# A change to a kernel

A Trainium2 kernel in raw Bass. Each change is traced through the code before it is run; then its result is given, and at the end why.

## The inputs

From the reference program:

~~~python
D_MODEL = 1024
BATCH = 1
SEQ = 2048
DEPTH = 2
DEC_BATCH = 8
DEC_SEQ = 1
PAST_LEN = 16384
PAGE_SIZE = 128
N_EVEN = (DEPTH + 1) // 2
N_ODD = DEPTH // 2
RMS_EPS = 1e-6
NORM_EPS = 1e-5
RET_HEADS = 4
RET_DK = D_MODEL // RET_HEADS // 2
RET_DV = D_MODEL // RET_HEADS
RET_QK_WIDTH = RET_HEADS * RET_DK
RET_V_WIDTH = RET_HEADS * RET_DV
RET_CHUNK = 128
ROPE_BASE = 10000.0
S5_GROUP = 16
S5_WIDTH = D_MODEL
S5_GROUPS = S5_WIDTH // S5_GROUP
S5_STATE = 64
S5_DT_MIN = 1e-3
S5_DT_MAX = 1e-1
HG_HEAD_DIM = 128
HG_WIDTH = D_MODEL
HG_HEADS = HG_WIDTH // HG_HEAD_DIM
HG_CHUNK = 64
MIX0_WIDTH = RET_V_WIDTH + S5_WIDTH
IN0_WIDTH = 2 * RET_QK_WIDTH + 2 * RET_V_WIDTH + 2 * S5_WIDTH
SPLIT0 = (RET_QK_WIDTH, 2 * RET_QK_WIDTH, 2 * RET_QK_WIDTH + RET_V_WIDTH,
          2 * RET_QK_WIDTH + 2 * RET_V_WIDTH, 2 * RET_QK_WIDTH + 2 * RET_V_WIDTH + S5_WIDTH)
IN1_WIDTH = 4 * HG_WIDTH
kernel_name = "retnet_s5_hgrn2_hybrid_step"
~~~

The reference program's inputs, by name, type and shape:

~~~text
x_prompt: float32 [1, 2048, 1024]
x_sample: float32 [8, 1, 1024]
state_ret: float32 [1, 8, 4, 128, 256]
state_s5_re: float32 [1, 8, 64, 64]
state_s5_im: float32 [1, 8, 64, 64]
state_hgrn: float32 [1, 8, 8, 128, 128]
norm_w: float32 [2, 1024]
final_norm_w: float32 [1024]
w_in0: float32 [1, 1024, 5120]
ret_gn_w: float32 [1, 1024]
s5_lam_re: float32 [1, 64, 64]
s5_lam_im: float32 [1, 64, 64]
s5_log_dt: float32 [1, 64]
s5_b_re: float32 [1, 64, 64, 16]
s5_b_im: float32 [1, 64, 64, 16]
s5_c_re: float32 [1, 64, 16, 64]
s5_c_im: float32 [1, 64, 16, 64]
s5_d: float32 [1, 1024]
s5_glu_w: float32 [1, 1024, 1024]
s5_glu_b: float32 [1, 1024]
w_out0: float32 [1, 2048, 1024]
w_in1: float32 [1, 1024, 4096]
hg_lower_bounds: float32 [2, 1024]
hg_norm_w: float32 [1, 1024]
w_out1: float32 [1, 1024, 1024]
~~~

## The kernel

This version passes the check below. Parts that the changes do not touch are left out, as marked.

~~~python
from contextlib import ExitStack, contextmanager
import concourse.bass as bass
from concourse import mybir
F32 = mybir.dt.float32
F32R = mybir.dt.float32r
ACT = mybir.ActivationFunctionType
ALU = mybir.AluOpType
P = 128
D = 1024
KD = D // P
T = 2048
NT = T // P
# ... lines 13 to 18 left out
RH, HH = 4, 8
# ... lines 20 to 27 left out
NTH = NT // 2
# ... lines 29 to 68 left out
def project(nc, tag, prelude, src, weights, n_strips, dst, consts, glu=None):
    with ExitStack() as ctx:
# ... lines 71 to 79 left out
        if norm:
# ... lines 81 to 84 left out
            stat = [sb(f"stat{i}", [P, 3]) for i in range(2)]
            eps = sb("eps", [P, 1])
        out_flat = [sb(f"out{i}", [P, 2 * L8 * YCH])[:] for i in range(2)]
        if glu:
            bias = sb("bias", [P, KD])
# ... lines 90 to 118 left out
        def _(sp):
# ... lines 120 to 124 left out
            if glu:
                sp.dma_start(bias[:], glu["bias"]).then_inc(const_ld, 16)
# ... lines 127 to 172 left out
        def _(act):
# ... lines 174 to 177 left out
            def square(t, i, par, n=P):
                act.wait_ge(x_ld[par], i * 16 + 16)
                act.wait_ge(tp_done, t + 1)
                act.activation(xn[par][0:n, :], xt[par][0:n, :], ACT.Square, scale=D ** -0.5,
                               accum_out=stat[par][0:n, 0:1]).then_inc(sq_done, 1)
                act.wait_ge(sq_done, t + 1)
                act.activation(stat[par][0:n, 1:2], stat[par][0:n, 0:1], ACT.Sqrt, bias=eps[0:n, :])\
# ... lines 185 to 215 left out
            if glu:
                act.wait_ge(const_ld, 16)
                with act.Fori(0, n_strips // 2) as i:
                    for par in range(2):
# ... lines 220 to 222 left out
                        for b, c0, n in BLOCKS:
# ... lines 224 to 226 left out
                            act.activation(sig[b % 2][:, 0:n], psum[:, bank_of(b), 0:n], ACT.Sigmoid,
                                           bias=bias[:, bass.ds(s, 1)]).then_inc(ev_done, 1)
# ... lines 229 to 239 left out
        def _(dve):
            def normalise(t, i, par, n=P):
                dve.wait_ge(rms_done, t + 1)
                dve.reciprocal(stat[par][0:n, 2:3], stat[par][0:n, 1:2]).then_inc(rstd_done, 1)
                dve.wait_ge(rstd_done, t + 1)
                dve.scalar_tensor_tensor(out=xn[par][0:n, :], in0=xt[par][0:n, :],
                                         scalar=stat[par][0:n, 2:3], in1=wrow[0:n, :],
# ... lines 247 to 252 left out
            if norm:
                dve.memset(eps[:], RMS_EPS).then_inc(eps_set, 1)
# ... lines 255 to 353 left out
def project_s5(nc, a, x_in, z, y_dram, out_p, out_s):
# ... lines 355 to 360 left out
    with ExitStack() as ctx:
# ... lines 362 to 376 left out
        stat = [sb(f"stat{i}", [P, 3]) for i in range(2)]
        eps = sb("eps", [P, 1])
# ... lines 379 to 570 left out
        def _(act):
# ... lines 572 to 578 left out
            def square(hf, t, tile, n):
# ... lines 580 to 583 left out
                act.activation(xn[par][0:n, :], xt[par][0:n, :], ACT.Square, scale=D ** -0.5,
                               accum_out=stat[par][0:n, 0:1]).then_inc(sq_done, 1)
                act.wait_ge(sq_done, no + 1)
                act.activation(stat[par][0:n, 1:2], stat[par][0:n, 0:1], ACT.Sqrt, bias=eps[0:n, :])\
# ... lines 588 to 660 left out
            act.activation(dt_[:], log_dt[:], ACT.Exp).then_inc(dt_done, 1)
            act.wait_ge(chain, 1)
            act.activation(mag[:], t0[:], ACT.Exp).then_inc(mag_done, 1)
# ... lines 664 to 675 left out
        def _(dve):
            def normalise(hf, t, tile, n):
                no, par = no_of(hf, t), no_of(hf, t) % 2
                dve.wait_ge(rms_done, no + 1)
                dve.reciprocal(stat[par][0:n, 2:3], stat[par][0:n, 1:2]).then_inc(rstd_done, 1)
                dve.wait_ge(rstd_done, no + 1)
                dve.scalar_tensor_tensor(out=xn[par][0:n, :], in0=xt[par][0:n, :],
                                         scalar=stat[par][0:n, 2:3], in1=wrow[0:n, :],
# ... lines 684 to 697 left out
            dve.memset(eps[:], RMS_EPS).then_inc(eps_set, 1)
# ... lines 699 to 739 left out
            link(dve.reciprocal(rden[:], den[:]))
# ... lines 741 to 994 left out
def combine(nc, tag, mix, n_k, w_out, x_in, x_out, final_w=None):
    with ExitStack() as ctx:
# ... lines 997 to 1006 left out
        if final_w is not None:
            wrow = sb("wrow", [P, D])
            stat = [sb(f"stat{i}", [P, 3]) for i in range(2)]
            eps = sb("eps", [P, 1])
# ... lines 1011 to 1027 left out
        def _(sp):
            if final_w is not None:
# ... lines 1030 to 1080 left out
        def _(dve):
            if final_w is not None:
                dve.memset(eps[:], RMS_EPS).then_inc(eps_set, 1)
# ... lines 1084 to 1088 left out
            if final_w is not None:
                dve.wait_ge(const_ld, 16)
            def tile(t, i, par, n):
# ... lines 1092 to 1096 left out
                if final_w is not None:
                    dve.wait_ge(rms_done, t + 1)
                    dve.reciprocal(stat[par][0:n, 2:3], stat[par][0:n, 1:2]).then_inc(rstd_done, 1)
                    dve.wait_ge(rstd_done, t + 1)
                    dve.scalar_tensor_tensor(out=xo[par][0:n, :], in0=xo[par][0:n, :],
                                             scalar=stat[par][0:n, 2:3], in1=wrow[0:n, :],
# ... lines 1103 to 1105 left out
        def _(act):
# ... lines 1107 to 1114 left out
            if final_w is not None:
# ... lines 1116 to 1120 left out
            def finish(t, i, par, n=P):
                act.wait_ge(sum_done, t + 3)
                if final_w is not None:
                    act.activation(sq[par][0:n, :], xo[par][0:n, :], ACT.Square, scale=D ** -0.5,
                                   accum_out=stat[par][0:n, 0:1]).then_inc(sq_done, 1)
                    act.wait_ge(sq_done, t + 1)
                    act.activation(stat[par][0:n, 1:2], stat[par][0:n, 0:1], ACT.Sqrt, bias=eps[0:n, :])\
# ... lines 1128 to 1146 left out
def retention(nc, a, z, mix, out_p, out_s):
    gammas = [1.0 - 2.0 ** (-5.0 - h) for h in range(RH)]
    with ExitStack() as ctx:
# ... lines 1150 to 1170 left out
        eps = sb("eps", [P, 1])
# ... lines 1172 to 1277 left out
        def _(act):
# ... lines 1279 to 1285 left out
            def deviation(t, par, n):
                act.wait_ge(mv_done, t + 1)
                act.activation(std[par][0:n, :], mv[par][0:n, :, 1], ACT.Sqrt, bias=eps[0:n, :]).then_inc(std_done, 1)
# ... lines 1289 to 1304 left out
        def _(dve):
            dve.memset(eps[:], NORM_EPS)
# ... lines 1307 to 1325 left out
            def norm_o(t, par, n):
                dve.wait_ge(std_done, t + 1)
                dve.reciprocal(rstd[par][0:n, :], std[par][0:n, :]).then_inc(rstd_done, 1)
# ... lines 1329 to 1469 left out
def project_hgrn(nc, a, x_in, z, mix, out_p, out_s, x_out):
# ... lines 1471 to 1474 left out
    H4, NG1, N_P1 = HH // 2, 4 * (HH // 2), 4 * HH
    N_HG = 4 * NTH
    BEGIN = NG1 + 2
    N_CONST = 6
    with ExitStack() as ctx:
# ... lines 1480 to 1486 left out
        xt, xn, stat = two("xt", [P, D]), two("xn", [P, D]), two("stat", [P, 3])
        out_buf = two("out", [P, COLS[0]])
        ident, wrow, eps = sb("ident", [P, P]), sb("wrow", [P, D]), sb("eps", [P, 1])
# ... lines 1490 to 1494 left out
        k_in, gate, cum, decay, q_ref, q_dec, k_dec, mixed = (two(n, [P, H4, P]) for n in (
            "k_in", "gate", "cum", "decay", "q_ref", "q_dec", "k_dec", "mixed"))
        k_ref = two("k_ref", [P, NSUB, H4, P])
        i_nat, k_nat, score, o_nat, square, log_f = (sb(n, [P, H4, P]) for n in (
            "i_nat", "k_nat", "score", "o_nat", "square", "log_f"))
        state = sb("state", [P, HH, P])
        mean_sq, o_rms, o_rstd = (two(n, [P, HH]) for n in ("mean_sq", "o_rms", "o_rstd"))
# ... lines 1502 to 1526 left out
        names = ("chain", "eb_done", "low_done", "act_done", "fa_done", "f_done", "k_in_done", "gate_done", "ln_done",
                 "cum_done", "rel_done", "expk_done", "expq_done", "kdec_done", "kref_done", "qref_done", "qdec_done",
                 "it_mm", "i_done", "kt_mm", "k_done", "sc_mm", "sc_done", "o_mm", "st_mm", "state_done", "osq_done",
                 "orms_done", "orstd_done", "o_done", "ot_mm", "mix_done")
        (chain, eb_done, low_done, act_done, fa_done, f_done, k_in_done, gate_done, ln_done, cum_done, rel_done,
         expk_done, expq_done, kdec_done, kref_done, qref_done, qdec_done, it_mm, i_done, kt_mm, k_done, sc_mm, sc_done,
         o_mm, st_mm, state_done, osq_done, orms_done, orstd_done, o_done, ot_mm, mix_done) = (sem(n) for n in names)
# ... lines 1534 to 1537 left out
        names = ("wo_hi_done", "wo_lo_done", "m_hi_done", "m_lo_done", "mm_done", "sum_done", "ysq_done", "yrms_done",
                 "yrstd_done", "y_done")
        (wo_hi_done, wo_lo_done, m_hi_done, m_lo_done, mm_done, sum_done, ysq_done, yrms_done, yrstd_done,
         y_done) = (sem(n) for n in names)
        N_STRIPS = 2 * N_P1
        N_STEPS = N_HG + 2
        OWN, OWN_END, OUT = 10, 20, 25
# ... lines 1545 to 1559 left out
        def heads(n):
            hg = n // NTH % 2
            return slice(H4 * hg, H4 * (hg + 1))
# ... lines 1563 to 1571 left out
        def out_tile(k):
            return k - OUT if 0 <= k - OUT < N_OUT else None
        def out_no(c):
            return (NT, NS) if c == NT else (c, P)
        block = ctx.enter_context(nc.Block())
        @block.sync
        def _(sp):
# ... lines 1579 to 1635 left out
            def load_mixed(c):
                tile, n = out_no(c)
# ... lines 1638 to 1648 left out
            def store_out(c):
                tile, n = out_no(c)
                sp.wait_ge(y_done, c + 1)
                sp.dma_start(x_out["x"][tile, :, :] if n == P else x_out["s"], xo[c % 2][0:n, :]).then_inc(y_st[c % 2], 16)
            for k in range(OUT + N_OUT):
# ... lines 1654 to 1656 left out
                for e in range(2):
                    if slot(k, e) is not None:
# ... lines 1659 to 1661 left out
                    if e == 0 and k + 1 < N_HG:
                        load_raw(k + 1)
                    if e == 0 and 0 <= k - 3 < N_HG:
                        store_mix(k - 3)
                    if e == 1:
# ... lines 1667 to 1671 left out
                        if own_head(k - 2) is not None:
                            store_own(k - 2 - OWN)
                        if own_head(k - 3) is not None and k - 3 - OWN + 4 < HH:
# ... lines 1675 to 1694 left out
                    if e == 1 and out_tile(k) is not None and out_tile(k) + 2 < N_OUT:
                        if out_tile(k) + 2 == NT:
                            sp.wait_ge(d_stored, 16)
                        load_mixed(out_tile(k) + 2)
                    if e == 0 and out_tile(k - 1) is not None:
                        store_out(out_tile(k - 1))
                if k == N_STEPS:
                    sp.wait_ge(state_done, N_HG + 1)
# ... lines 1703 to 1708 left out
        def _(pool):
# ... lines 1710 to 1728 left out
            def queries(n):
# ... lines 1730 to 1734 left out
                pool.tensor_tensor(q_dec[par][:], decay[par][:], raw[par][:, 0:H4, :], ALU.mult).then_inc(qdec_done, 1)
                if n >= 2:
                    pool.wait_ge(mix_done, n - 1)
                pool.tensor_tensor(gate[par][:], raw[par][:, 3 * H4:4 * H4, :], bcast(head_w[:, heads(n)], 2, P),
# ... lines 1739 to 1751 left out
            def split_mixed(c):
                n = out_no(c)[1]
# ... lines 1754 to 1761 left out
            split(0)
            for g in range(BEGIN):
                split(g + 1)
            for k in range(OUT + N_OUT):
                for e in range(2):
                    if slot(k, e) is not None and slot(k, e) + 1 < N_STRIPS:
                        split(slot(k, e) + 1)
                    if k < N_HG:
                        (keys, queries)[e](k)
                    if k == OWN - 1 and e == 0:
                        own_gates()
                if k == LAST_STRIP:
                    pool.wait_ge(blk_done, blocks_to(N_STRIPS))
                    for r in range(KD):
                        pool.wait_ge(wo_ld[r % 4], 16 * (r // 4 + 1))
                        pool.tensor_copy(wo_hi[:, r, :], wo_raw[r % 4]).then_inc(wo_hi_done, 1)
                        if r < 2:
                            split_mixed(r)
                elif out_tile(k) is not None and out_tile(k) + 2 < N_OUT:
                    split_mixed(out_tile(k) + 2)
        @block.scalar
        def _(act):
            def square_x(hf, t, tile, n):
                no, par = no_of(hf, t), no_of(hf, t) % 2
                act.wait_ge(x_ld[par], 16 * (no // 2 + 1))
                if no >= 2:
                    act.wait_ge(tp_done, no - 1)
                act.activation(xn[par][0:n, :], xt[par][0:n, :], ACT.Square, scale=D ** -0.5,
                               accum_out=stat[par][0:n, 0:1]).then_inc(sq_done, 1)
                act.wait_ge(sq_done, no + 1)
                act.activation(stat[par][0:n, 1:2], stat[par][0:n, 0:1], ACT.Sqrt, bias=eps[0:n, :])\
                    .then_inc(rms_done, 1)
            def high(hf, t, tile, n):
                no, par = no_of(hf, t), no_of(hf, t) % 2
                act.wait_ge(tp_done, no + 1)
                if hf:
                    act.wait_ge(blk_done, blocks_to(N_P1 - 1) + (t * P + n - 1) // 344 + 1)
                act.activation(h_hi[:, :, t * P:t * P + n], tp_view(hf, par, n), ACT.Copy).then_inc(hi_done, 1)
            def prelude(hf):
                tiles = tiles_of(hf)
                square_x(hf, *tiles[0])
                for front, back in zip(tiles[1:], tiles):
                    square_x(hf, *front)
                    high(hf, *back)
                high(hf, *tiles[-1])
            def log_gates(n, with_own=False):
                par = n % 2
                act.wait_ge(ld[par], 16 * (n // 2 + 1))
                for s in (0, 3 * H4):
                    r = raw[par][:, s:s + H4, :]
                    act.activation(r, r, ACT.Silu)
                if with_own:
                    act.wait_ge(d_ld, 16)
                    act.activation(own_q, own_q, ACT.Silu)
                    act.activation(own_g, own_g, ACT.Silu)
                r = raw[par][:, H4:2 * H4, :]
                act.activation(r, r, ACT.Sigmoid).then_inc(act_done, 1)
                if with_own:
                    act.activation(own_f, own_f, ACT.Sigmoid).then_inc(dgate_done, 1)
                act.wait_ge(act_done, n + 1)
                if n:
                    act.wait_ge(cum_done, n)
                for h in range(H4):
                    at = heads(n).start + h
                    ins = act.activation(log_f[:, h, :], raw[par][:, H4 + h, :], ACT.Ln,
                                         scale=one_less[:, at:at + 1], bias=low[:, at:at + 1])
                ins.then_inc(ln_done, 1)
            def values(n):
                act.wait_ge(it_mm, n + 1)
                if n:
                    act.wait_ge(st_mm, n)
                act.activation(i_nat[:], ps_turn, ACT.Copy).then_inc(i_done, 1)
            def turned_keys(n):
                act.wait_ge(kt_mm, n + 1)
                act.activation(k_nat[:], ps_s, ACT.Copy).then_inc(k_done, 1)
            def square_o(n):
                par = n % 2
                act.wait_ge(o_mm, n + 1)
                for h in range(H4):
                    ins = act.activation(square[:, h, :], ps_o[:, h, :], ACT.Square, scale=P ** -0.5,
# ... lines 1842 to 1848 stand in the diff
                act.activation(k_dec[par][:], k_dec[par][:], ACT.Exp).then_inc(expk_done, 1)
                act.activation(decay[par][:], cum[par][:], ACT.Exp)
                act.wait_ge(rel_done, n * PIECES + 2)
                act.activation(q_ref[par][:], q_ref[par][:], ACT.Exp).then_inc(expq_done, 1)
                for j in range(NSUB):
                    k = k_ref[par][:, j, :, 0:SUB * (j + 1)]
                    act.wait_ge(rel_done, n * PIECES + (j + 3))
                    act.activation(k, k, ACT.Exp).then_inc(expk_done, 1)
            act.wait_ge(eps_set, 1)
            act.wait_ge(chain, 2)
            act.activation(e_b[:], bounds[:], ACT.Exp).then_inc(eb_done, 1)
            prelude(0)
            act.wait_ge(low_done, 1)
            log_gates(0)
            def square_own():
                act.wait_ge(o_copied, HH)
                for h in range(HH):
                    ins = act.activation(square[0:NS, h % H4, :], o_all[:, h, :], ACT.Square, scale=P ** -0.5,
                                         accum_out=d_sq[:, h:h + 1])
                    if h % H4 == H4 - 1:
                        ins.then_inc(dsq_done, 1)
                        act.wait_ge(dsq_done, h // H4 + 1)
                act.activation(d_rms[:], d_sq[:], ACT.Sqrt, bias=eps[0:NS, :]).then_inc(drms_done, 1)
            def square_out(c):
                par, n = c % 2, out_no(c)[1]
                act.wait_ge(sum_done, c + 1)
                if c == 0:
                    act.wait_ge(wo_lo_done, KD)
# ... lines 1877 to 1883 stand in the diff
                if 0 <= k - 1 < N_HG:
                    values(k - 1)
                if k == OWN_END:
                    square_own()
                if 0 <= k - 2 < N_HG:
# ... lines 1889 to 1894 stand in the diff
                    turned_keys(k - 1)
                if k + 1 < N_HG:
                    log_gates(k + 1, k == OWN - 2)
        @block.vector
        def _(dve):
            def normalise(hf, t, tile, n):
                no, par = no_of(hf, t), no_of(hf, t) % 2
                dve.wait_ge(rms_done, no + 1)
                dve.reciprocal(stat[par][0:n, 2:3], stat[par][0:n, 1:2]).then_inc(rstd_done, 1)
                dve.wait_ge(rstd_done, no + 1)
                dve.scalar_tensor_tensor(out=xn[par][0:n, :], in0=xt[par][0:n, :],
                                         scalar=stat[par][0:n, 2:3], in1=wrow[0:n, :],
                                         op0=ALU.mult, op1=ALU.mult).then_inc(xn_done, 1)
            def lower(hf, t, tile, n):
                no, par = no_of(hf, t), no_of(hf, t) % 2
                dve.wait_ge(hi_done, no + 1)
                cols = slice(t * P, t * P + n)
                dve.tensor_tensor(h_lo[:, :, cols], tp_view(hf, par, n), h_hi[:, :, cols].bitcast(F32),
                                  ALU.subtract).then_inc(lo_done, 1)
            def prelude(hf):
                tiles = tiles_of(hf)
                normalise(hf, *tiles[0])
                for front, back in zip(tiles[1:], tiles):
                    normalise(hf, *front)
                    lower(hf, *back)
                lower(hf, *tiles[-1])
            def evict(g, blocks):
                if g is None:
                    return
                hf, par = half_of(g), g % 2
                for b, (c0, n) in enumerate(HBLOCKS[hf]):
                    if b not in blocks:
                        continue
                    if b == 0 and g >= 2:
                        dve.wait_ge(stored[par], store_count(g))
                    dve.wait_ge(blk_done, blocks_to(g) + b + 1)
                    dve.tensor_copy(out_buf[par][:, c0:c0 + n], ps[:, b, 0:n])\
                        .then_inc(ev_done, 1)
            links = [0]
            def link(ins):
                links[0] += 1
                ins.then_inc(chain, 1)
                dve.wait_ge(chain, links[0])
            def sum_logs(n):
                par = n % 2
                dve.wait_ge(act_done, n + 1)
                if n >= 2:
                    dve.wait_ge(kref_done, n - 1)
                dve.scalar_tensor_tensor(out=k_in[par][:], in0=raw[par][:, H4:2 * H4, :], scalar=1.0,
                                         in1=bcast(less_one[:, heads(n)], 2, P), op0=ALU.subtract, op1=ALU.mult)\
                    .then_inc(k_in_done, 1)
                dve.wait_ge(ln_done, n + 1)
                for h in range(H4):
                    ins = dve.tensor_tensor_scan(cum[par][:, h, :], ones[:], log_f[:, h, :], 0.0,
                                                 ALU.mult, ALU.add)
                ins.then_inc(cum_done, 1)
            def relative(n):
                par = n % 2
                c = cum[par]
                dve.wait_ge(cum_done, n + 1)
                if n >= 2:
                    dve.wait_ge(kt_mm, n - 1)
                    dve.wait_ge(sc_mm, n - 1)
                dve.tensor_tensor(k_dec[par][:], bcast(c[:, :, P - 1], 2, P), c[:], ALU.subtract)\
                    .then_inc(rel_done, 1)
                split = c[:].rearrange("p h (j s) -> p (h j) s", s=SUB)
                dve.tensor_tensor(q_ref[par][:].rearrange("p h (j s) -> p (h j) s", s=SUB), split,
                                  bcast(split[:, :, MID], 2, SUB), ALU.subtract).then_inc(rel_done, 1)
                for j in range(NSUB):
                    m = SUB * (j + 1)
                    dve.tensor_tensor(k_ref[par][:, j, :, 0:m], bcast(c[:, :, SUB * j + MID], 2, m),
                                      c[:, :, 0:m], ALU.subtract).then_inc(rel_done, 1)
            def take_state(n):
                dve.wait_ge(st_mm, n + 1)
                for h in range(H4):
                    at = heads(n).start + h
                    ins = dve.scalar_tensor_tensor(out=state[:, at, :], in0=state[:, at, :],
                                                   scalar=decay[n % 2][:, h, P - 1:P], in1=ps_s[:, h, :],
                                                   op0=ALU.mult, op1=ALU.add)
# ... lines 1974 to 1981 stand in the diff
                dve.tensor_tensor(o_nat[:], ps_o, bcast(o_rstd[par][:, 0:H4], 2, P), ALU.mult).then_inc(o_done, 1)
            def mask_scores(n):
                dve.wait_ge(sc_mm, n + 1)
                if n:
                    dve.wait_ge(o_mm, n)
                dve.tensor_tensor(score[:], ps_score, bcast(causal[:], 1, H4), ALU.mult).then_inc(sc_done, 1)
            def mix_o(n):
                par = n % 2
                dve.wait_ge(ot_mm, n + 1)
                dve.wait_ge(gate_done, n + 1)
                if n >= 2:
                    dve.wait_ge(mix_st[par], 16 * (n // 2))
                dve.tensor_tensor(mixed[par][:], ps_turn, gate[par][:], ALU.mult).then_inc(mix_done, 1)
            def queries(n):
                par = n % 2
                dve.wait_ge(expq_done, n + 1)
                dve.tensor_tensor(q_ref[par][:], q_ref[par][:], raw[par][:, 0:H4, :], ALU.mult).then_inc(qref_done, 1)
            dve.memset(eps[:], RMS_EPS).then_inc(eps_set, 1)
            dve.wait_ge(const_ld, 16 * N_CONST)
            link(dve.tensor_tensor(top[:], bounds[:, 0], bounds[:, 1], ALU.max))
            link(dve.tensor_tensor(bounds[:], bounds[:], bcast(top[:], 1, 2), ALU.subtract))
            prelude(0)
            dve.wait_ge(eb_done, 1)
            link(dve.tensor_tensor(tot[:], e_b[:, 0], e_b[:, 1], ALU.add))
            link(dve.reciprocal(rtot[:], tot[:]))
            link(dve.tensor_tensor(e_b[:], e_b[:], bcast(rtot[:], 1, 2), ALU.mult))
            link(dve.tensor_tensor(low[:], e_b[:, 0], e_b[:, 1], ALU.add))
            link(dve.tensor_tensor(low[:], low[:], e_b[:, 0], ALU.subtract))
            link(dve.tensor_scalar(less_one[:], low[:], -1.0, None, ALU.add))
            dve.tensor_scalar(one_less[:], low[:], -1.0, 1.0, ALU.mult, ALU.add).then_inc(low_done, 1)
            for par in range(2):
                dve.memset(k_ref[par][:], 0.0)
            dve.memset(ones[:], 1.0)
            dve.memset(state[:], 0.0).then_inc(state_done, 1)
            dve.wait_ge(state_done, 1)
            for g in range(BEGIN):
                evict(g, (0, 1, 2))
            sum_logs(0)
            def own_queries():
                dve.wait_ge(dk_done, 1)
                for hg in range(2):
                    ins = dve.tensor_tensor(q_own[:, H4 * hg:H4 * (hg + 1)], bcast(own_q[:, hg], 2, NS),
                                            bcast(eye8[:], 1, H4), ALU.mult)
                ins.then_inc(qown_done, 1)
            def own_keys(h):
                dve.wait_ge(own_mm, h + 1)
                if h:
                    dve.wait_ge(kv_mm, 2 * h)
                dve.tensor_copy(i_own[:], ps_own[0:NS, 0, :])
                dve.tensor_tensor(k_own, bcast(ps_own[0:NS, 1, :], 1, NS), bcast(ident[0:NS, 0:NS], 2, P), ALU.mult)\
                    .then_inc(own_done, 1)
                s = s_state[h % 4]
                dve.wait_ge(s_ld[h % 4], 16 * (h // 4 + 1))
                dve.tensor_tensor(s, s, bcast(own_f[:, h // H4, h % H4, :], 2, P), ALU.mult).then_inc(dec_done, 1)
            def add_own(h, c):
                s = s_state[h % 4][:, 4 * c:4 * c + 4, :]
                dve.wait_ge(dec_done, h + 1)
                dve.wait_ge(kv_mm, 2 * h + c + 1)
                dve.tensor_tensor(s, s, ps_kv, ALU.add).then_inc(kv_done, 1)
            def copy_own(h):
                dve.wait_ge(s_read, h + 1)
                dve.tensor_copy(o_all[:, h, :], ps_own[0:NS, 2, :]).then_inc(o_copied, 1)
            def norm_own():
                dve.wait_ge(drms_done, 1)
                dve.reciprocal(d_rstd[:], d_rms[:]).then_inc(drstd_done, 1)
                dve.wait_ge(drstd_done, 1)
                dve.tensor_tensor(o_all[:], o_all[:], bcast(d_rstd[:], 2, P), ALU.mult).then_inc(do_done, 1)
            def mix_own():
                dve.wait_ge(dt_mm, 1)
                dve.tensor_tensor(mixed_d, ps[:, 2, 0:HH * NS].rearrange("p (h n) -> p h n", n=NS), gate_d, ALU.mult)\
                    .then_inc(dmix_done, 1)
            def add_out(c):
                par, n = c % 2, out_no(c)[1]
                dve.wait_ge(mm_done, c + 1)
                dve.wait_ge(xi_ld[par], 16 * (c // 2 + 1))
                if c >= 2:
                    dve.wait_ge(y_st[par], 16 * (c // 2))
                dve.tensor_tensor(xo[par][0:n, :], ps[0:n, 2 * par:2 * par + 2, :].rearrange("p h c -> p (h c)"),
# ... lines 2060 to 2067 stand in the diff
                dve.scalar_tensor_tensor(out=xo[par][0:n, :], in0=xo[par][0:n, :], scalar=stat[par][0:n, 2:3],
                                         in1=wrow[0:n, :], op0=ALU.mult, op1=ALU.mult).then_inc(y_done, 1)
            for k in range(OUT + N_OUT + 1):
                if k == BEFORE_B:
                    prelude(1)
                if 0 <= k - 2 < N_HG:
                    take_state(k - 2)
                if k < N_HG:
                    relative(k)
                if 0 <= k - 2 < N_HG:
                    norm_o(k - 2)
                if own_head(k - 1) is not None:
                    add_own(k - 1 - OWN, 0)
                if own_head(k - 2) is not None:
                    copy_own(k - 2 - OWN)
                if k == OWN_END:
                    norm_own()
                if out_tile(k - 1) is not None:
                    add_out(k - 1 - OUT)
                evict(slot(k, 0), (0, 1, 2))
                if 0 <= k - 1 < N_HG:
                    mask_scores(k - 1)
                if 0 <= k - 2 < N_HG:
                    mix_o(k - 2)
                if k < N_HG:
                    queries(k)
                if k == OWN - 1:
                    own_queries()
                if own_head(k - 1) is not None:
                    add_own(k - 1 - OWN, 1)
                if own_head(k) is not None:
                    own_keys(k - OWN)
                if k == OWN_END:
                    mix_own()
                evict(slot(k, 1), (0, 1))
                if k + 1 < N_HG:
                    sum_logs(k + 1)
                evict(slot(k, 1), (2,))
                if k == LAST_STRIP:
                    for r in range(KD):
                        dve.wait_ge(wo_hi_done, r + 1)
                        dve.tensor_tensor(wo_lo[:, r, :], wo_raw[r % 4], wo_hi[:, r, :].bitcast(F32), ALU.subtract)\
                            .then_inc(wo_lo_done, 1)
                if out_tile(k - 1) is not None:
                    norm_out(k - 1 - OUT)
        @block.tensor
        def _(pe):
            pe.wait_ge(const_ld, 16 * N_CONST)
            def prelude(hf):
                if hf:
                    pe.wait_ge(ev_done, blocks_to(N_P1))
                for t, _, n in tiles_of(hf):
                    no, par = no_of(hf, t), no_of(hf, t) % 2
                    pe.wait_ge(xn_done, no + 1)
                    if hf == 0 and no >= 2:
                        pe.wait_ge(lo_done, no - 1)
                    if hf and t:
                        pe.wait_ge(lo_done, no)
                    for k in range(KD):
                        ins = pe.transpose(tp_view(hf, par, n)[:, k, :], xn[par][0:n, k * P:(k + 1) * P],
                                           ident[0:n, 0:n])
                    ins.then_inc(tp_done, 1)
            def strip(g):
                if g is None:
                    return
                hf, s, par = half_of(g), g % N_P1, g % 2
                pe.wait_ge(w_lo_done, g + 1)
                for b, (c0, n) in enumerate(HBLOCKS[hf]):
                    if s == 0:
                        pe.wait_ge(lo_done, min(no_of(hf, (c0 + n + P - 1) // P), no_of(hf, len(tiles_of(hf)))))
                    before = blocks_to(g - 1) + b + 1 if g else 0
                    if before:
                        pe.wait_ge(ev_done, before)
                    bank = ps[:, b, 0:n]
                    for k in range(KD):
                        for j, (wv, h) in enumerate(((w_hi, h_hi), (w_hi, h_lo), (w_lo, h_hi))):
                            ins = pe.matmul(bank, wv[par][:, k, :], h[:, k, c0:c0 + n],
                                            start=(k == 0 and j == 0), stop=(k == KD - 1 and j == 2))
                    ins.then_inc(blk_done, 1)
            def turn_k(n):
                pe.wait_ge(kdec_done, n + 1)
                pe.wait_ge(state_done, n + 1)
                for s in range(H4):
                    ins = pe.transpose(ps_s[:, s, :], k_dec[n % 2][:, s, :], ident[:])
                ins.then_inc(kt_mm, 1)
            def scores(n):
                par = n % 2
                pe.wait_ge(kref_done, n + 1)
                pe.wait_ge(qref_done, n + 1)
                if n:
                    pe.wait_ge(sc_done, n)
                for h in range(H4):
                    for j in range(NSUB):
                        cols = slice(j * SUB, (j + 1) * SUB)
                        ins = pe.matmul(ps_score[:, h, cols], k_ref[par][:, j, h, :], q_ref[par][:, h, cols],
                                        start=True, stop=True)
                ins.then_inc(sc_mm, 1)
            def turn_o(n):
                pe.wait_ge(i_done, min(n + 2, N_HG))
                pe.wait_ge(o_done, n + 1)
                for s in range(H4):
                    ins = pe.transpose(ps_turn[:, s, :], o_nat[:, s, :], ident[:])
                ins.then_inc(ot_mm, 1)
            def outputs(n):
# ... lines 2172 to 2179 left out
                for h in range(H4):
# ... lines 2181 to 2184 left out
                for h in range(H4):
                    ins = pe.matmul(ps_s[:, h, :], k_nat[:, h, :], i_nat[:, h, :], start=True, stop=True)
                ins.then_inc(st_mm, 1)
            def turn_i(n):
# ... lines 2189 to 2194 left out
                for s in range(H4):
                    ins = pe.transpose(ps_turn[:, s, :], raw[par][:, 2 * H4 + s, :], ident[:])
                ins.then_inc(it_mm, 1)
            def turn_own(h):
# ... lines 2199 to 2205 left out
                pe.transpose(ps_own[0:NS, 0, :], own_i[:, h // H4, h % H4, :], ident[:])
# ... lines 2207 to 2228 left out
            def out_part(c, half):
                par, n = c % 2, out_no(c)[1]
# ... lines 2231 to 2249 left out
            for k in range(OUT + N_OUT):
# ... lines 2251 to 2253 left out
                if out_tile(k) is not None:
                    out_part(k - OUT, 0)
                if 0 <= k - 1 < N_HG:
                    turn_k(k - 1)
                    scores(k - 1)
                if 0 <= k - 2 < N_HG:
                    turn_o(k - 2)
                if own_head(k - 1) is not None:
                    own_states(k - 1 - OWN, 1)
                if own_head(k) is not None:
# ... lines 2264 to 2267 left out
                if out_tile(k) is not None:
                    out_part(k - OUT, 1)
                if 0 <= k - 1 < N_HG:
                    outputs(k - 1)
                if own_head(k) is not None:
                    own_states(k - OWN, 0)
                if own_head(k - 1) is not None:
                    own_outputs(k - 1 - OWN)
                if k < N_HG:
                    turn_i(k)
def program(nc, a, o):
# ... lines 2279 to 2290 left out
    project(nc, "pg", "y5", {"y": y5.rearrange("h (k p) l c -> k p h (l c)", p=P)}, a["glu_w"], KD,
            {"z": m0["z"], "zs": m0["zs"], "first": KD}, consts,
            glu={"bias": a["glu_b"], "z": z0["z"], "zs": z0["zs"], "gate0": 24})
# ... lines 2294 to 2327 left out
def tables():
# ... lines 2329 to 2338 left out
    scale = P ** -0.5
    mask = np.where(diff >= 0, np.exp(log_gamma[:, None, None] * np.maximum(diff, 0)) * scale, 0.0)
    return {
# ... lines 2342 to 2345 left out
        "k_decay": (np.exp(log_gamma[:, None] * (P - 1.0 - i)) * scale).T.astype(f),
# ... lines 2347 to 2369 left out
~~~

## The check

Each version is built for the chip and then run in the instruction-level simulator with its race detector on. The run must end, and the outputs must be finite and agree with the reference within bounds. A version can fail by a data race, a semaphore race, a deadlock, NaN or inf, wrong values, a read of memory that it has not written, or a refusal by the build. The simulator fills memory that was never written with NaN and refuses most reads of bytes that still belong to an earlier tile. The race detector takes semaphore waits and drains, with what follows from them, as order. Queue order serves between TensorE's matmuls and transposes, except in the row-tile case below; on another engine it does not order a compute instruction's write after an earlier compute instruction's read, whatever the distance. It also counts as data races, when nothing orders them, two engines on one PSUM bank and 32-partition quadrant, reads included; two matmuls from different row tiles of one tiling mode into one bank and quadrant; and two Pool instructions in which different Q7 cores both read or both write the same 16 partitions, the cores being counted from each operand's start partition. A wait on an engine's compute instruction covers its earlier compute instructions. Most reads of SBUF or PSUM bytes last written under another tensor's name are refused, padding included.

## Change 1, to the kernel above

~~~diff
--- before.py
+++ after.py
@@ -1842,7 +1842,11 @@
                                          accum_out=mean_sq[par][:, h:h + 1])
                 ins.then_inc(osq_done, 1)
                 act.wait_ge(osq_done, n + 1)
-                act.activation(o_rms[par][:, 0:H4], mean_sq[par][:, 0:H4], ACT.Sqrt, bias=eps[:]).then_inc(orms_done, 1)
+                act.activation(o_rms[par][:, 0:H4], mean_sq[par][:, 0:H4], ACT.Ln, bias=eps[:]).then_inc(orms_done, 1)
+            def scale_o(n):
+                par = n % 2
+                act.wait_ge(orms_done, n + 1)
+                act.activation(o_rstd[par][:, 0:H4], o_rms[par][:, 0:H4], ACT.Exp, scale=-0.5).then_inc(orstd_done, 1)
             def exps(n):
                 par = n % 2
                 act.wait_ge(rel_done, n * PIECES + 1)
@@ -1877,7 +1881,11 @@
                 act.activation(sq[par][0:n, :], xo[par][0:n, :], ACT.Square, scale=D ** -0.5,
                                accum_out=stat[par][0:n, 0:1]).then_inc(ysq_done, 1)
                 act.wait_ge(ysq_done, c + 1)
-                act.activation(stat[par][0:n, 1:2], stat[par][0:n, 0:1], ACT.Sqrt, bias=eps[0:n, :]).then_inc(yrms_done, 1)
+                act.activation(stat[par][0:n, 1:2], stat[par][0:n, 0:1], ACT.Ln, bias=eps[0:n, :]).then_inc(yrms_done, 1)
+            def scale_out(c):
+                par, n = c % 2, out_no(c)[1]
+                act.wait_ge(yrms_done, c + 1)
+                act.activation(stat[par][0:n, 2:3], stat[par][0:n, 1:2], ACT.Exp, scale=-0.5).then_inc(yrstd_done, 1)
             for k in range(OUT + N_OUT + 1):
                 if k == BEFORE_B:
                     prelude(1)
@@ -1889,6 +1897,10 @@
                     square_o(k - 2)
                 if out_tile(k - 1) is not None:
                     square_out(k - 1 - OUT)
+                if 0 <= k - 2 < N_HG:
+                    scale_o(k - 2)
+                if out_tile(k - 1) is not None:
+                    scale_out(k - 1 - OUT)
                 if k < N_HG:
                     exps(k)
                 if 0 <= k - 1 < N_HG:
@@ -1974,8 +1986,6 @@
                 ins.then_inc(state_done, 1)
             def norm_o(n):
                 par = n % 2
-                dve.wait_ge(orms_done, n + 1)
-                dve.reciprocal(o_rstd[par][:, 0:H4], o_rms[par][:, 0:H4]).then_inc(orstd_done, 1)
                 dve.wait_ge(orstd_done, n + 1)
                 if n:
                     dve.wait_ge(ot_mm, n)
@@ -2060,8 +2070,6 @@
                                   xi[par][0:n, :], ALU.add).then_inc(sum_done, 1)
             def norm_out(c):
                 par, n = c % 2, out_no(c)[1]
-                dve.wait_ge(yrms_done, c + 1)
-                dve.reciprocal(stat[par][0:n, 2:3], stat[par][0:n, 1:2]).then_inc(yrstd_done, 1)
                 dve.wait_ge(yrstd_done, c + 1)
                 if c == 0:
                     dve.wait_ge(final_ld, 16)
~~~

### Trace

1. Hunks in order.
 - Hunk 1: `square_o` changes Sqrt to Ln into `o_rms[par][:, 0:H4]`. A new `scale_o(n)` on ScalarE waits `orms_done` and writes `o_rstd[par][:, 0:H4]` by Exp with scale -0.5, incrementing `orstd_done`.
 - Hunk 2: `square_out` changes Sqrt to Ln into `stat[par]` column 1. A new `scale_out(c)` writes column 2 and increments `yrstd_done`.
 - Hunk 3: the ScalarE loop calls `scale_o(k - 2)` and then `scale_out(k - 1 - OUT)`, both after `square_out`.
 - Hunk 4: `norm_o` on VectorE loses the wait on `orms_done` and the reciprocal.
 - Hunk 5: `norm_out` on VectorE loses the wait on `yrms_done` and the reciprocal.

2. Arithmetic and operands. exp(-0.5 * ln(m + eps)) equals (m + eps)^-0.5, which is what reciprocal of the square root gave. `mean_sq` is nonnegative and `eps` is 1e-6, so the Ln argument is positive. All operands are fp32 in SBUF. `ACT.Ln` with a tile bias and `ACT.Exp` already appear in this kernel. The Trainium skill's ScalarE page gives out = func(scale * in + bias), so the scale multiplies the logarithm as intended. The shapes are [P, 4] and [n, 1] on both sides. No value fault arises here.

3. Does `scale_o` read `o_rms` before Ln has landed? Ln has `.then_inc(orms_done, 1)`, and `scale_o` has `act.wait_ge(orms_done, n + 1)`. For n=0 the wait needs 1 and for n=31 it needs 32, one increment per n. VectorE then reads `o_rstd` behind `dve.wait_ge(orstd_done, n + 1)`, which the Exp increments. The removed `orms_done` wait is implied by that one.

4. Could `scale_o(n)` overwrite `o_rstd[par]` while `norm_o(n-2)` still reads it from VectorE? `square_o(n)` waits `o_mm` at n+1. On TensorE, `outputs(n)` runs in iteration k=n+1, after `turn_o(n-1)`, which has `pe.wait_ge(o_done, n + 1)` with its argument n-1, so it needs `o_done` at n. That is `norm_o(n-1)` done, and `norm_o(n-2)` with it. For n=2 this covers `norm_o(0)`. The same chain orders the Ln write of `o_rms[par]` at n after `scale_o(n-2)` read it, since `norm_o(n-2)` waited on that Exp. Closed by `turn_o`.

5. `stat[par]` column 2 across tiles: `scale_out(c+2)` writes it and `norm_out(c)` read it. `square_out(c+2)` waits `sum_done` at c+3, from `add_out(c+2)`. That instruction stands after `norm_out(c)` on VectorE, and also waits `y_st[par]`, whose store waited `y_done` at c+1. For c=0 the wait on `sum_done` also covers the earlier `normalise` accesses of `stat` on VectorE. Column 1 is read by `scale_out(c)`, which `norm_out(c)` waited for through `yrstd_done`, so the later Ln write is ordered as well.

6. Loop order. `scale_o(k-2)` stands behind `square_out(k-1-OUT)` on ScalarE. Can both be active in one trip? T=2048 gives NT=16 and NTH=8, so `N_HG = 4 * NTH` is 32. `OUT` is 25. `0 <= k - 2 < N_HG` holds for k from 2 to 33. `out_tile(k - 1)` is first not None at k=26, since tile 0 exists whatever the exact `N_OUT`. The two overlap from k=26 to k=33.

7. Early and middle trips. At k=2, ScalarE runs `square_o(0)`, skips `square_out`, and runs `scale_o(0)`; VectorE's `norm_o(0)` receives `orstd_done` at 1. At k=20, `square_own` precedes `square_o(18)`. It waits `o_copied` at HH=8. With `OWN` = 10 and HH=8, own heads go with k=10 to 17, so `copy_own(7)` runs on VectorE at k=19, before the `norm_o(18)` of k=20. `norm_own` at k=20 follows `norm_o(18)` and no ScalarE line before `scale_o(18)` needs it. These trips proceed.

8. Trip k=26 on ScalarE, in program order: `square_o(24)`; then `square_out(0)`, which begins with `act.wait_ge(sum_done, c + 1)`, needing `sum_done` at 1; only then `scale_o(24)`, which brings `orstd_done` to 25.

9. Trip k=26 on VectorE, in program order: `take_state(24)`, `relative(26)`, `norm_o(24)`, and later `add_out(0)`. `norm_o(24)` now blocks on `dve.wait_ge(orstd_done, n + 1)`, needing 25. The only line that increments `sum_done` in this part is the addition in `add_out`, which carries `ALU.add).then_inc(sum_done, 1)`; its first call, `add_out(0)`, stands behind that block.

10. Does anything break the circle? Before the edit VectorE produced `orstd_done` itself from `orms_done`, which `square_o(24)` raised ahead of `square_out(0)`. After it, `orms_done` reaches 25 but nobody on VectorE uses it. The remaining source of `orstd_done` is `scale_o`, and each call increments once, so the value stays 24 after `scale_o(23)` of k=25. The Trainium skill's PSUM page says the ScalarE and VectorE queues are strict FIFO, so neither engine passes its blocked wait. ScalarE waits for `add_out(0)`, which waits for `norm_o(24)`, which waits for `scale_o(24)`, which waits behind ScalarE's own blocked `square_out(0)`.

11. Other places: `scale_out` follows `square_out` of the same tile, and `norm_out` stands at the end of the VectorE trip after `add_out`, so that pair alone forms no circle. Hunk 5 adds nothing more.

12. Weighing: accesses are ordered and values agree, so no race or numeric fault comes first. The wait circle at k=26 holds on every schedule, because program order on both engines fixes it. The forecast is that the run will stop there with ScalarE and VectorE waiting on each other.

Verdict before the run: it deadlocks (chance of passing: 3 in 100).

### Result

The version deadlocked.

~~~text
DeadlockException: Deadlock detected!
simulate(): machine quiescent with 45 timeline(s) still parked — deadlock:
  core 0 I-10327: parked on SemWait { wait: SyncWait { sync_type: semaphore, id: 198, ant_name: Some("p1_sum_done"), wait_mode: sem_ge_imm, wait_value: Some(1), wait_reg: None }, receive_overhead_ns: 4 }
  core 0 I-12171: parked on SemWait { wait: SyncWait { sync_type: semaphore, id: 173, ant_name: Some("p1_orstd_done"), wait_mode: sem_ge_imm, wait_value: Some(25), wait_reg: None }, receive_overhead_ns: 11 }
  core 0 I-18440: parked on SemWait { wait: SyncWait { sync_type: semaphore, id: 174, ant_name: Some("p1_o_done"), wait_mode: sem_ge_imm, wait_value: Some(25), wait_reg: None }, receive_overhead_ns: 29 }
~~~

## Trying a fix

Steps 8 to 10 found it. `p1_sum_done` at 1 parks `square_out(0)`; `p1_orstd_done` at 25 parks `norm_o(24)`; `p1_o_done` at 25 is TensorE's `turn_o(24)`, downstream. `scale_o` must precede `square_out`; `scale_out` already follows its own tile's square.

~~~diff
--- before.py
+++ after.py
@@ -1896,9 +1896,7 @@
                 if 0 <= k - 2 < N_HG:
                     square_o(k - 2)
+                    scale_o(k - 2)
                 if out_tile(k - 1) is not None:
                     square_out(k - 1 - OUT)
-                if 0 <= k - 2 < N_HG:
-                    scale_o(k - 2)
-                if out_tile(k - 1) is not None:
                     scale_out(k - 1 - OUT)
                 if k < N_HG:
~~~

`scale_o(24)` waits only for the Ln just issued, so `orstd_done` reaches 25 before ScalarE blocks on `sum_done`, and `norm_o(24)` and `add_out(0)` can follow. Increment counts stay the same. Reuse of `o_rstd` remains ordered through `o_done`, and of `stat` through `sum_done`. The remaining risk is a hidden fault after k=26, such as an alias in the left-out lines or the accuracy of Ln followed by Exp; both look small. Chance of passing: 92 in 100.

The patched version passed the check.

The run confirms that the wait circle is gone. It shows nothing of accuracy beyond the bounds, and the patched version was not run on a chip. The patch cures the fault, keeps the whole change, and gives up only the place of `square_out` between the Ln of `square_o` and the Exp of `scale_o`. "`scale_o` must precede `square_out`" is too strong: breaking any one link suffices. The forecast's `o_done` order rests on the left-out `o_mm` increment.

## Why change 1 failed

The deciding rule comes from the code's order, with the Trainium skill's page PSUM — Partial Sum Buffer stating that ScalarE and VectorE queues are strict FIFO. Before the change, VectorE made the reciprocal's count itself from `square_o`, which ran ahead of `square_out`. After it, that count comes from `scale_o(24)`, queued behind the wait of `square_out(0)` on `add_out(0)`, which is itself queued behind `norm_o(24)`. Program order alone makes these waits unsatisfiable, so a chip would hang too (not run).

The trace in hindsight. The forecast was right, by the true cause. Steps 8 to 10 decided it, and they hold.

Step 4 rests on the left-out increment of `o_mm` in `outputs`. The end of the overlap at k=33 in step 6 needs `N_OUT` of at least 8, which is not printed. Step 7 takes own heads as k=10 to 17 though the body of `own_head` is left out. None of these bears on the verdict. The deadlock itself does not test the overwrite orders of steps 4 and 5; the patched version passed with the waits they rely on in place.

To carry over. When a producer moves from one in-order engine to another, check in each trip where several stages overlap that no wait ahead of it on the new engine needs work queued behind its consumer.
